# A change to a kernel

A Trainium2 kernel in raw Bass. Each change is traced through the code before it is run; then its result is given, and at the end why.

## The inputs

From the reference program:

~~~python
D_MODEL = 1024
BATCH = 1
SEQ = 1024
DEPTH = 1
DEC_BATCH = 8
DEC_SEQ = 4
PAST_LEN = 4096
PAGE_SIZE = 128
POOL_WINDOWS = (2, 4, 8, 16)
N_POOL_GROUPS = len(POOL_WINDOWS)
POOL_WIDTH = D_MODEL // 2
POOL_GROUP = POOL_WIDTH // N_POOL_GROUPS
POOL_HIST = max(POOL_WINDOWS) - 1
ATTN_GROUPS = ((128, 1), (512, 4), (2048, 16))
N_ATTN_GROUPS = len(ATTN_GROUPS)
HEAD_DIM = 64
HEADS_PER_GROUP = D_MODEL // 256
GROUP_WIDTH = HEADS_PER_GROUP * HEAD_DIM
ROPE_THETA = 10000.0
QB = 128
D_FF = 11 * D_MODEL // 4
CONV_W = 3
RMS_EPS = 1e-6
GATE_OFF = POOL_WIDTH + 3 * N_ATTN_GROUPS * GROUP_WIDTH
IN_WIDTH = GATE_OFF + 2 * D_MODEL
kernel_name = 'hybrid_pool_dilated_attn_convffn_step'
_drawn_inputs = setup_inputs
def setup_inputs(seed: int = 0) -> dict:
    key = jax.random.key(seed)
    ks = iter(jax.random.split(key, 32))
    def nrm(shape, scale):
        return scale * jax.random.normal(next(ks), shape, jnp.float32)
    wb = [min(w, PAST_LEN) for w, _ in ATTN_GROUPS]
    kvs = (DEPTH, DEC_BATCH)
    hd = (HEADS_PER_GROUP, HEAD_DIM)
    return {
        'x_prompt': nrm((BATCH, SEQ, D_MODEL), 1.0),
        'x_sample': nrm((DEC_BATCH, DEC_SEQ, D_MODEL), 1.0),
        'state_pool': nrm((DEPTH, DEC_BATCH, POOL_HIST, POOL_WIDTH), 1.0),
        'cache_k_w128': nrm(kvs + (wb[0],) + hd, 1.0),
        'cache_v_w128': nrm(kvs + (wb[0],) + hd, 1.0),
        'cache_k_w512': nrm(kvs + (wb[1],) + hd, 1.0),
        'cache_v_w512': nrm(kvs + (wb[1],) + hd, 1.0),
        'cache_k_w2048': nrm(kvs + (wb[2],) + hd, 1.0),
        'cache_v_w2048': nrm(kvs + (wb[2],) + hd, 1.0),
        'state_ffn_conv': nrm((DEPTH, DEC_BATCH, CONV_W - 1, 2 * D_FF), 1.0),
        'norm_mix_pre': 1.0 + nrm((DEPTH, D_MODEL), 0.05),
        'norm_mix_post': 1.0 + nrm((DEPTH, D_MODEL), 0.05),
        'norm_ffn_pre': 1.0 + nrm((DEPTH, D_MODEL), 0.05),
        'norm_ffn_post': 1.0 + nrm((DEPTH, D_MODEL), 0.05),
        'w_in': nrm((DEPTH, D_MODEL, IN_WIDTH), D_MODEL ** -0.5),
        'b_gate': nrm((DEPTH, 2 * D_MODEL), 0.1),
        'pool_w': nrm((DEPTH, N_POOL_GROUPS, POOL_GROUP, POOL_GROUP), POOL_GROUP ** -0.5),
        'pool_scale': 1.0 + nrm((DEPTH, POOL_WIDTH), 0.1),
        'w_branch_pool': nrm((DEPTH, POOL_WIDTH, D_MODEL), POOL_WIDTH ** -0.5),
        'w_branch_attn': nrm((DEPTH, GROUP_WIDTH, D_MODEL), GROUP_WIDTH ** -0.5),
        'w_out': nrm((DEPTH, D_MODEL, D_MODEL), D_MODEL ** -0.5),
        'ffn_w_up': nrm((DEPTH, D_MODEL, 2 * D_FF), D_MODEL ** -0.5),
        'ffn_conv_w': nrm((DEPTH, CONV_W, 2 * D_FF), CONV_W ** -0.5),
        'ffn_conv_b': nrm((DEPTH, 2 * D_FF), 0.02),
        'ffn_w_down': nrm((DEPTH, D_FF, D_MODEL), D_FF ** -0.5),
    }
def setup_inputs(seed=0):
    import zlib
    import numpy as np
    out = dict(_drawn_inputs(seed))
    spreads = {}
    factors = {'ffn_conv_b': 3.542}
    for name, (base, spread) in spreads.items():
        noise = np.random.default_rng([zlib.crc32(name.encode()), seed]).standard_normal(out[name].shape)
        drawn = base * np.exp(spread * noise) if base else spread * noise
        out[name] = __import__('jax').numpy.asarray(drawn.astype(out[name].dtype))
    for name, factor in factors.items():
        out[name] = (out[name] * factor).astype(out[name].dtype)
    return out
~~~

## The kernel

This version passes the check below. Parts that the changes do not touch are left out, as marked.

~~~python
from contextlib import ExitStack
import numpy as np
import concourse.bass as bass
from concourse import mybir
F32 = mybir.dt.float32
F32R = mybir.dt.float32r
ALU = mybir.AluOpType
ACT = mybir.ActivationFunctionType
AX_X = mybir.AxisListType.X
P = 128
D = 1024
KC = D // P
# ... lines 13 to 15 left out
T = TP + TS
# ... lines 17 to 30 left out
NTILE = 9
# ... lines 32 to 37 left out
U0 = NG * 8
# ... lines 39 to 47 left out
def constants():
# ... lines 49 to 52 left out
    both = np.concatenate([cos, -sin, sin], axis=1)
# ... lines 54 to 65 left out
    cnt = np.ones((P, 4, 16), np.float32)
# ... lines 67 to 69 left out
def build(nc, io):
    ctx = ExitStack()
    with ctx:
# ... lines 73 to 75 left out
        def at(offset):
            place = [base + offset]
            def sb(name, shape, dt=F32):
                t = nc.alloc_sbuf_tensor_at(name, shape, dt, offset=place[0])
                place[0] += -(-4 * int(np.prod(shape[1:])) // 64) * 64
                assert place[0] <= nc.sbuf_usable_end, name
                return t
            sb.end = lambda: place[0] - base
            return sb
# ... lines 85 to 94 left out
        rstd = sb("rstd", [P, 2, NTILE])
# ... lines 96 to 108 left out
        assert sb.end() == PNAT + 4 * D
# ... lines 110 to 123 left out
        xnat = sb("xnat", [P, NTILE, D])
# ... lines 125 to 140 left out
        sb = at(W_END)
        xr = [sb(f"xr{s}", [P, D]) for s in range(4)]
        hn = [sb(f"hn{s}", [P, D]) for s in range(2)]
        par_a = sb("par_a", [NPAR_A, P])
        par_b = sb("par_b", [NPAR_B, P])
        assert sb.end() <= ROPE
        Y = X_END
        sb = at(Y)
        poolT_hi = sb("poolT_hi", [P, 4, T], F32R)
        poolT_lo = sb("poolT_lo", [P, 4, T], F32R)
        Z = sb.end()
        merged = sb("merged", [P, KC, T])
        SPT = sb.end()
        sPT = sb("sPT", [P, NG, P])
        SPT_END = sb.end()
        sct = sb("sct", [P, NG, P])
        srow = sb("srow", [P, NG, 3, DH])
        snew = sb("snew", [P, NT, 2, DH])
        smp = [at(SAT_END)("smp0", [P, HK, 2 * TS], F32R), sb("smp1", [P, HK, 2 * TS], F32R)]
        assert QKV_END <= Z
        sb, sb_ = at(PNAT), at(SPT)
        vnat = [sb(f"vnat{s}", [P, GW]) for s in range(3)] + [sb_("vnat3", [P, GW])]
        assert sb.end() <= SAT_END and sb_.end() <= SPT_END
        sb = at(Z)
        vr = [sb(f"vr{s}", [P, GW]) for s in range(10)]
        QKT = sb.end()
        qkT = [sb(f"qkT{s}", [P, 4, P]) for s in range(3)]
        PM = sb.end()
        Pm = sb("Pm", [P, NH, 2 * P])
        PTm = sb("PTm", [P, NH, 2 * P])
        mask = sb("mask", [P, 3 * P])
        negm = sb("negm", [P, NH])
        ost = [sb(f"ost{s}", [P, OW]) for s in range(4)]
# ... lines 174 to 179 stand in the diff
        S_ = sb("S_", [P, NK])
        P_ = sb("P_", [P, NK])
        sq = sb("sq", [P, NT + 2, DH])
        sb = at(Y)
        sga = [sb(f"sga{s}", [P, T]) for s in range(2)]
        ba_stage = sb("ba_stage", [P, 2, D])
        ba_hi = sb("ba_hi", [P, 2, D], F32R)
        ba_lo = sb("ba_lo", [P, 2, D], F32R)
        assert sb.end() <= Z
        EW = 16 + TP + NB * 20
        sb = at(V)
        pext = sb("pext", [P, EW])
        psum_a = sb("psum_a", [P, EW])
        psum_b = sb("psum_b", [P, EW])
        zp = sb("zp", [P, T])
        zp_hi = sb("zp_hi", [P, T], F32R)
        zp_lo = sb("zp_lo", [P, T], F32R)
        pw_stage = sb("pw_stage", [P, 4, P])
        pw_hi = sb("pw_hi", [P, 4, P], F32R)
        pw_lo = sb("pw_lo", [P, 4, P], F32R)
        phist = sb("phist", [NB * HIST, PW])
        ptail = sb("ptail", [P, 4, HIST + TS])
        assert sb.end() <= Y
        sb = at(V)
        sg = sb("sg", [P, T])
        ct = sb("ct", [P, NG, OW])
        vt = [sb(f"vt{g}", [P, 1 if g == 0 else NT, GW]) for g in range(NG)]
        cnum = sb("cnum", [P, NG, GW])
        an = sb("an", [P, NTILE - 1, GW])
        cmx = sb("cmx", [P, NH])
        cd = sb("cd", [P, NG, NH])
        ce = sb("ce", [P, NG, NH])
        cwt = sb("cwt", [P, NG, NH])
# ... lines 213 to 217 left out
        wo_stage = [sb(f"wo_stage{k}", [P, D]) for k in range(4)]
        assert sb.end() <= Y
        BA_STAGE = Y + 2 * 4 * T
        wo_stage += [at(o)(f"wo_stage{4 + i}", [P, D]) for i, o in enumerate((BA_STAGE, BA_STAGE + 4 * D, TW, TW + 4 * D))]
        sb = at(HT)
        wo_hi = sb("wo_hi", [P, KC, D], F32R)
        wo_lo = sb("wo_lo", [P, KC, D], F32R)
# ... lines 225 to 227 left out
        mg_lo = at(Z)("mg_lo", [P, KC, T], F32R)
        row = at(PNAT)("row", [P, D])
        sb = at(Z + 4 * KC * T)
        gpost = sb("gpost", [P, D])
        gb2 = sb("gb2", [P, D])
        h2_hi, h2_f = at(Z)("h2_hi", [P, KC, T], F32R), at(Z)("h2_f", [P, KC, T])
# ... lines 234 to 236 left out
        xb = [at(XB + 4 * D * i)(f"xb{i}", [P, D]) for i in range(4)]
# ... lines 238 to 246 left out
        wd_hi = [sb("wd_hi0", [P, D], F32R), at(HT + 4 * HK * HALF)("wd_hi1", [P, D], F32R)]
        wd_lo = [sb("wd_lo0", [P, D], F32R), at(HT + 4 * HK * HALF + 4 * D)("wd_lo1", [P, D], F32R)]
# ... lines 249 to 252 left out
        wd_stage = [at(TW + 4 * D * i)(f"wd_stage{i}", [P, D]) for i in range(2)]
# ... lines 254 to 261 left out
        ws_sum = [at(XB + 4 * D + 4 * HK * P * i)(f"ws_sum{i}", [P, HK, P]) for i in range(4)]
        sb = at(XB + 3 * 4 * D)
# ... lines 264 to 267 left out
        sb = at(Z + 4 * KC * T)
# ... lines 269 to 273 left out
        for i, sb in ((2, at(Y)), (3, at(Z))):
            wd_stage.append(sb(f"wd_stage{i}", [P, D]))
            wd_hi.append(sb(f"wd_hi{i}", [P, D], F32R))
            wd_lo.append(sb(f"wd_lo{i}", [P, D], F32R))
# ... lines 278 to 280 left out
            assert sb.end() in (Y + 4 * HK * T, Z + 4 * HK * T)
        sb, sb_ = at(Y + 4 * HK * T), at(Z + 4 * HK * T)
        gfin = sb("gfin", [P, D])
        ytmp = [sb(f"ytmp{i}", [P, D]) for i in range(3)]
        fjunk = sb_("fjunk", [P, D])
        fsum = sb_("fsum", [TS, D])
# ... lines 287 to 289 left out
        PS = ctx.enter_context(nc.psum_tensor("PS", [P, 8, 512], F32))
# ... lines 291 to 295 left out
        x2s = nc.dram_tensor("x2s", (T, D), F32, kind="Internal").ap()
        xp, xs = io["x_prompt"][0], io["x_sample"].rearrange("b t d -> (b t) d")
        w_in = io["w_in"][0].rearrange("(k p) n -> p k n", p=P)
        w_bp = io["w_branch_pool"][0].rearrange("(k p) n -> p k n", p=P)
        w_ba = io["w_branch_attn"][0].rearrange("(k p) n -> p k n", p=P)
        w_out = io["w_out"][0].rearrange("(k p) n -> p k n", p=P)
        w_up = io["ffn_w_up"][0].rearrange("(k p) n -> p k n", p=P)
        w_dn = io["ffn_w_down"][0].rearrange("(k p) n -> k p n", p=P)
        yp, ys = io["y_prompt"][0], io["y_sample"].rearrange("b t d -> (b t) d")
        caches = [(io[f"cache_k_w{w}"][0].rearrange("b w h d -> b w (h d)"),
                   io[f"cache_v_w{w}"][0].rearrange("b w h d -> b w (h d)")) for w, _ in WINDOWS]
        outs = {(n, g, s): io[f"{n}{WINDOWS[g][0]}_{s}"][0].rearrange("b w h d -> b w (h d)")
# ... lines 308 to 340 left out
        pool_set = sem("pool_set")
# ... lines 342 to 347 left out
        gain_in = sem("gain_in")
# ... lines 349 to 351 left out
        hn_ready = [sem(f"hn_ready{n}") for n in range(2)]
        ht_turned = [sem(f"ht_turned{n}") for n in range(2)]
# ... lines 354 to 430 left out
        o_ss = sem("o_ss")
# ... lines 432 to 459 left out
        t_step, t_hi_done, t_lo_done, x2_out = a_scored, a_pT_lo, a_pv, a_pT
# ... lines 461 to 470 left out
        def _(sp):
# ... lines 472 to 475 left out
            def load_xr(n):
                if n >= 4:
                    sp.wait_ge(hn_ready[0], n - 3)
                if n < 8:
                    sp.dma_start(xr[n % 4][:, :], xp[n * P:n * P + P]).then_inc(xr_in[n % 4], 16)
                else:
                    sp.dma_start(xr[0][0:OWN, :], xp[LAST:TP]).then_inc(xr_in[0], 16)
                    sp.dma_start(xr[0][OWN:P, :], xs).then_inc(xr_in[0], 16)
# ... lines 484 to 507 left out
            sp.dma_start(rope[:, :, :], io["c_rope"]).then_inc(rope_in, 16)
# ... lines 509 to 516 left out
            def load_item(g, b):
# ... lines 518 to 522 left out
                sp.dma_start(qb[n % 2][:, :, :], zs[g, b * NT:b * NT + NT, 0:GW].partition_broadcast(P))\
# ... lines 524 to 571 left out
            sp.dma_start(pw_stage[:, :, :], io["pool_w"][0].rearrange("g c d -> c g d")).then_inc(phist_in, 16)
            sp.dma_start(phist[:, :], io["state_pool"][0].rearrange("b i c -> (b i) c")).then_inc(phist_in, 16)
# ... lines 574 to 596 left out
            def load_ga(i):
                for a in range(2):
                    c0 = GATE + D + (2 * i + a) * P
# ... lines 600 to 606 left out
            sp.dma_start(gpost[:, :], io["norm_mix_post"][0].partition_broadcast(P)).then_inc(gain_in, 16)
            sp.dma_start(gb2[:, :], io["norm_ffn_pre"][0].partition_broadcast(P)).then_inc(gain_in, 16)
# ... lines 609 to 622 left out
            ch = io["state_ffn_conv"][0].rearrange("b i (a f p) -> (b i) f a p", a=2, p=P)
# ... lines 624 to 641 left out
            for i, n in enumerate(ORDER):
# ... lines 643 to 646 left out
                if i + 4 < NTILE:
                    sp.wait_ge(hn_ready[1], i + 1)
                    load_x(i + 4)
            sp.wait_ge(pool_set, 2)
# ... lines 651 to 659 left out
            shift(io["pool_s"][0, :, 0:HIST - NT, :], io["state_pool"][0, :, NT:HIST, :])
# ... lines 661 to 681 left out
            sp.wait_ge(p_done, 7 * FC - 1 + U0)
            load_down(3)
            sp.wait_ge(p_done, 7 * FC + U0)
            sp.dma_start(gfin[:, :], io["norm_ffn_post"][0].partition_broadcast(P)).then_inc(gain_in, 16)
            def store_y(i):
                n = DOWN_ORDER[i]
                sp.wait_ge(y_ready, i + 1)
                dst, part = (ys, slice(0, TS)) if n == 8 else (yp[n * P:n * P + P], slice(0, P))
                sp.dma_start(dst, ytmp[i % 3][part, :]).then_inc(y_out[i % 3], 16)
            for q in range(NWD, len(DOWN)):
                load_down(q)
                if q == 8:
                    for i in range(2):
                        sp.wait_ge(act_out[i], 16 * (FC // 2))
                    for i in range(2):
                        rows = x2s[i * TP // 2:(i + 1) * TP // 2, :].rearrange("(n p) d -> p n d", p=P)
                        sp.dma_start(xnat[:, 4 * i:4 * i + 4, :], rows).then_inc(x_in[i], 16)
                    sp.dma_start(xnat[0:TS, 8, :], x2s[TP:T, :]).then_inc(x_in[2], 16)
                if q % FC == 8 and q > FC:
                    for x in range(3):
                        store_y(3 * (q // FC - 1) + x)
            for n in range(6, NTILE):
                store_y(n)
            for s in range(3):
                sp.wait_ge(y_out[s], 16 * 3)
            for s in range(3):
                sp.wait_ge(zr_out[s], zr_stored(2 * NTILE + 6 + s))
            sp.wait_ge(v_out, 16)
            for s in range(4):
                sp.wait_ge(vn_out[s], vn_stored(2, NU))
            sp.wait_ge(state_out, 16 * N_STATE)
            sp.wait_ge(cache_out, 16 * N_CACHE)
# ... lines 714 to 721 stand in the diff
                             (par_a[20:20 + 2 * FC, :], io["ffn_conv_b"][0].rearrange("(j p) -> j p", p=P)),
                             (par_a[20 + 2 * FC:NPAR_A, :], io["ffn_conv_w"][0, 2].rearrange("(j p) -> j p", p=P)),
                             (par_b[:, :], io["ffn_conv_w"][0, 0:2].rearrange("a (j p) -> (a j) p", p=P))):
                pool.dma_start(dst, src).then_inc(const_in, 16)
            def store_v(g, u):
                if u < NU:
                    pool.wait_ge(v_ready, g * NU + u + 1)
                else:
                    pool.wait_ge(s_step, 2 * g + 2)
                if u == NU:
                    pool.dma_start(zs[g, :, 2 * GW:QKV], vsm[0:TS, :]).then_inc(zsm_out, 16)
                elif g == 0:
                    pool.dma_start(outs["v", 0, "p"][0], vr[u][:, :]).then_inc(v_out, 16)
                else:
                    pool.dma_start(zv[g - 1, u * P:u * P + P, :], vnat[u % 4][:, :]).then_inc(vn_out[u % 4], 16)
                    if g == 2 or u >= 4:
                        r0 = u * P if g == 2 else (u - 4) * P
                        pool.dma_start(outs["v", g, "p"][0, r0:r0 + P, :], vnat[u % 4][:, :]).then_inc(vn_out[u % 4], 16)
            def store_qk(g, j):
                pool.wait_ge(rope_done, g * NTILE + j + 1)
                if j == 0:
                    pool.dma_start(zs[g, :, 0:2 * GW], zr[0][0:TS, :]).then_inc(zsm_out, 16)
                else:
                    pool.dma_start(keep_rows(outs["k", g, "p"][0], g, j - 1), zr[j % 3][:, GW:2 * GW]).then_inc(zr_out[j % 3], 16)
            def store_attn(g, u):
                n = g * NU + u
                pool.wait_ge(a_out, n + 1)
                pool.dma_start(rows_of(os_[g], g, u), ost[n % 4][:, :]).then_inc(ost_out[n % 4], 16)
            def sample_product(g, b):
                n = g * NB + b
                pool.wait_ge(sk_in[n % 2], 32 * (n // 2 + 1))
                k = kt[n % 2][:, 0:1, :].to_broadcast([P, NT, GW]) if g == 0 else kt[n % 2][:, :, :]
# ... lines 754 to 779 left out
            state(io["pool_p"][0, 0], pnat[0:HIST, :])
            for b in range(NB):
                state(io["pool_s"][0, b, HIST - NT:HIST, :], pnat[HIST + NT * b:HIST + NT * (b + 1), :])
# ... lines 783 to 798 left out
            def second_half(i):
                n = ORDER[i]
                a, b = max(n * P - HALF, 0), n * P + tile_of(n)[1] - HALF
                pool.wait_ge(t_step, U0 + 2 * HALF_TILES.index(i) + 2)
                pool.tensor_tensor(t_sum[3][:, :, a:b], t_sum[2][:, :, a:b], h1[:, 0:HK, a:b], ALU.subtract)
                pool.tensor_tensor(t_sum[4][:, :, a:b], h1[:, HK:KC, a:b], t_sum[2][:, :, a:b], ALU.subtract).then_inc(t_sums, 1)
            def low_t(count, n, b):
                pool.wait_ge(t_hi_done, U0 + count)
                pool.tensor_tensor(t_lo[n][:, :, b * BH:(b + 1) * BH], t_sum[n][:, :, b * BH:(b + 1) * BH],
                                   t_hi[n][:, :, b * BH:(b + 1) * BH].bitcast(F32), ALU.subtract).then_inc(t_sums, 1)
            for i in HALF_TILES[:3]:
                second_half(i)
            pool.wait_ge(x2_out, 16 * 7 + U0)
            pool.wait_ge(hn_ready[1], 7)
            sums(0)
            pool.wait_ge(o_mm, 9 + 2)
            pool.memset(chist[:, :, :], 0.0).then_inc(pool_set, 1)
            low_t(1, 2, 0)
            cp = io["conv_p"][0, 0].rearrange("i (a f p) -> i f a p", a=2, p=P)
            cs = io["conv_s"][0].rearrange("b i (a f p) -> (b i) f a p", a=2, p=P)
            def store(i, x, more=True):
                f = i * 2 + x
                pool.wait_ge(act_ready, f + 1)
                pool.dma_start(acts[bass.ds(f * P, P), :], cact[x][:, :]).then_inc(act_out[x], 16)
                if more:
                    sums(f + 2)
                pool.wait_ge(cnat_done, f + 1)
                pool.dma_start(cp[:, bass.ds(f, 1)].rearrange("r o a p -> r (o a) p"), cnat[0:2, :, :]).then_inc(cnat_out, 16)
                pool.dma_start(cs[:, bass.ds(f, 1)].rearrange("r o a p -> r (o a) p"), cnat[2:2 + 2 * NB, :, :])\
                    .then_inc(cnat_out, 16)
            sums(1)
            with pool.Fori(0, FC // 2 - 1) as i:
                for x in range(2):
                    store(i, x)
            for x in range(2):
                store(FC // 2 - 1, x, False)
        @block.tensor
# ... lines 836 to 843 stand in the diff
                pe.wait_ge(hn_ready[u], n + 1)
                pe.wait_ge(ht_done[u], n + 1)
                for c in range(KC):
                    last = pe.transpose(PS[:, bank + c // 4, (c % 4) * P:(c % 4 + 1) * P],
                                        tiles[s][:, c * P:(c + 1) * P], ident[:, :])
                last.then_inc(ht_turned[u], 1)
            def sample_rows(bank, w_hi, w_lo, width, k):
                passes = (((2 * TS, smp[k // HK][:, k % HK, :], w_hi), (TS, smp[k // HK][:, k % HK, 0:TS], w_lo)))
                for i, (rows, x, w) in enumerate(passes if k < KC - 1 else passes[::-1]):
                    last = pe.matmul(PS[0:rows, bank, 0:width], x, w[:, k, :], start=(k == 0 and i == 0), stop=(k == KC - 1 and i == 1))
                return last
            def v_slot(g, n):
                bank = n % 2
                if n >= 2:
                    pe.wait_ge(v_ready, g * NU + n - 1)
                else:
                    need(pe, rope_done, g * NTILE - 1 + n)
                if g == 0:
                    pe.wait_ge(ht_done[0], n + 1 + 2)
                for k in range(KC):
                    if n == 0:
                        pe.wait_ge(qw_lo, g * 16 + k + 1)
                    if n == NU:
                        last = sample_rows(bank, wv_hi, wv_lo, GW, k)
                        continue
                    for i, (x, w) in enumerate(((hT_hi, wv_hi), (hT_hi, wv_lo), (hT_lo, wv_hi))):
                        last = pe.matmul(PS[:, bank, 0:GW], tokens(x, 0, n, k), w[:, k, :],
                                         start=(k == 0 and i == 0), stop=(k == KC - 1 and i == 2))
                last.then_inc(v_done, 1)
            def qk_slot(g, j):
                bank = (j + 1) % 2
                if j >= 2:
# ... lines 876 to 1104 left out
            def turn_out(i):
                rows, bank = tile_of(ORDER[i])[1], 6 if i == 8 else 4 + 2 * (i % 2)
                pe.wait_ge(hn_ready[1], i + 1)
# ... lines 1108 to 1111 left out
                last.then_inc(ht_turned[1], 1)
# ... lines 1113 to 1182 left out
            for G in range(3):
                tiles = [(3 * G + x, (3 * G + x) % 4, x * P) for x in range(3)]
# ... lines 1185 to 1198 left out
                for f in range(FC - LATE):
                    pe.wait_ge(wd_lo_done, G * FC + f + 1)
                    for n, pair, t0 in [tiles[1], tiles[2], tiles[0]] if G == 0 else tiles:
                        if f == 0 and n == 0:
                            pe.wait_ge(c_out, 7 * FC + U0)
                        if f == 0 and n == 3:
                            pe.wait_ge(cnat_done, FC)
                        if f == 0 and n >= 4:
                            pe.wait_ge(f_free, n - 3)
                        mm = part(f, n, pair, t0)
                    mm.then_inc(wd_used, 1)
                    if G == 0 and f == 2:
                        turn_tails(FC - 1)
                late = [tiles[DOWN_ORDER[3 * G + x] - 3 * G] for x in range(3)]
                for x, (n, pair, t0) in enumerate(late):
                    for f in range(FC - LATE, FC):
                        pe.wait_ge(wd_lo_done, G * FC + f + 1)
                        mm = part(f, n, pair, t0)
                        if x == 2:
                            mm.then_inc(wd_used, 1)
                        elif f == FC - 1:
                            mm.then_inc(f_mm, 1)
        @block.scalar
        def _(act):
            def credit(s, n):
                act.nop().then_inc(s, n)
            credit(ss_done, 1)
            credit(sig_done, 1)
            def split_turned(u, n):
                t0, c0 = (TP, OWN) if n == 8 else (n * P, 0)
                bank = 2 + 2 * u + 2 * (n % 2)
                act.wait_ge(ht_turned[u], n + 1 + 2)
                act.activation(hT_hi[:, :, t0:t0 + P - c0],
                               PS[:, bank:bank + 2, :].rearrange("p b (c t) -> p (b c) t", t=P)[:, :, c0:P],
                               ACT.Copy).then_inc(ht_hi[u], 1)
                if n == 8:
                    for h in range(2):
# ... lines 1236 to 1242 stand in the diff
                act.wait_ge(xr_in[n % 4], 16 * (n // 4 + 1 + (n == 8)))
                act.wait_ge(ss_done, n + 1)
                act.activation(junk[:, :], xr[n % 4][:, :], ACT.Square, accum_out=ss[:, 0, n:n + 1]).then_inc(ss_done, 1)
                act.wait_ge(ss_done, n + 2)
                act.activation(rms[:, 0, n:n + 1], ss[:, 0, n:n + 1], ACT.Sqrt, bias=eps[:, 0:1], scale=1.0 / D)\
                   .then_inc(rms_done[0], 1)
            def split_qw(g, part, k):
                width, dst = ((GW, wv_hi), (2 * GW, wqk_hi))[part]
                act.wait_ge(qw_in[k % 4], g * 64 + 16 * (2 * part + k // 4 + 1))
                if k == 0:
                    need(act, (v_done, qk_done)[part], g * NTILE)
                act.activation(dst[:, k, :], qw_stage[k % 4][:, 0:width], ACT.Copy).then_inc(qw_hi, 1)
            def copy_v(g, n):
                if n == NU:
                    return
                act.wait_ge(v_done, g * NTILE + n + 1)
                if g:
                    need(act, vn_out[n % 4], vn_stored(g, n))
                act.activation((vnat[n % 4] if g else vr[n])[:, :], PS[:, n % 2, 0:GW], ACT.Copy).then_inc(v_ready, 1)
            def copy_turned(g, u):
                act.wait_ge(a_turned, g * NU + u + 1)
                act.activation(qkT[u % 3][:, :, :].rearrange("p c t -> p (c t)"), PS[:, 6 if g == 2 else 2, :],
                               ACT.Copy).then_inc(a_qkT, 1)
            def exps(g, u):
                n = g * NU + u
                lo = 0 if has_prev(g, u) else P
                act.wait_ge(a_negm, n + 1)
                for h in range(NH):
                    last = act.activation(Pm[:, h, lo:2 * P], Pm[:, h, lo:2 * P], ACT.Exp,
                                          bias=negm[:, h:h + 1], scale=SCALE,
                                          accum_out=ost[n % 4][:, GW + NH + h:GW + NH + h + 1])
                last.then_inc(a_exp, 1)
            def probs_out(g, u):
                n = g * NU + u
                b0 = 0 if has_prev(g, u) else 1
                act.wait_ge(a_pT, n + 1)
                need(act, a_pv, n)
                if g == 2:
                    act.activation(PTm[:, :, P:2 * P], PS[:, 5, :].rearrange("p (h k) -> p h k", h=NH), ACT.Copy).then_inc(a_pT_lo, 1)
                else:
                    act.activation(PTm[:, 0:2, b0 * P:2 * P], PS[:, 5, :].rearrange("p (h k) -> p h k", h=2)[:, :, b0 * P:2 * P],
                                   ACT.Copy).then_inc(a_pT_lo, 1)
            def beat(g, j):
                if 0 <= j - 4 < NU:
                    probs_out(g, j - 4)
                if 0 <= j - 2 < NU:
                    copy_turned(g, j - 2)
                if 0 <= j - 3 < NU:
                    exps(g, j - 3)
# ... lines 1292 to 1297 stand in the diff
                split_qw(0, 0, k)
            square(2)
            split_turned(0, 1)
            for n in range(NTILE):
                if n + 3 < NTILE:
                    square(n + 3)
                if n + 2 < NTILE:
                    split_turned(0, n + 2)
                if n < KC:
                    split_qw(0, 1, n)
                copy_v(0, n)
            act.wait_ge(par_turned, 1)
            act.activation(cols[:, :], PS[:, 6, 0:NPAR_A + NPAR_B], ACT.Copy).then_inc(par_done, 1)
            def split_tw(pair, s, kc):
                act.wait_ge(tw_in[s], pair * 16 + 16)
                act.wait_ge(tp_done[s], pair)
                act.activation(tw_hi[s][:, 0:kc, :], tw_stage[s][:, 0:kc, :], ACT.Copy).then_inc(tw_hi_done, 1)
            def pool_ext(m):
                s = m % 2
                act.wait_ge(tp_done[s], m // 2 + 1)
                act.wait_ge(pool_hist_t, 1)
                if m:
                    act.wait_ge(p_zp, m)
                act.activation(pext[:, 16:16 + 2 * BW], PS[:, 3 * s:3 * s + 2, 0:BW], ACT.Copy)
                act.activation(pext[:, 16 + 2 * BW:16 + TP], PS[:, 3 * s + 2, 0:BW - TS], ACT.Copy)
                act.activation(pext[:, 16 + TP:EW].rearrange("p (b t) -> p b t", t=20)[:, :, 16:20],
                               PS[:, 3 * s + 2, BW - TS:BW].rearrange("p (b t) -> p b t", t=NT), ACT.Copy)
                act.activation(pext[:, 16 + TP:EW].rearrange("p (b t) -> p b t", t=20)[:, :, 1:16],
                               PS[:, 6, m * P:m * P + NB * HIST].rearrange("p (b t) -> p b t", t=HIST), ACT.Copy)
                act.activation(ptail[:, m, :], PS[:, 3 * s + 2, BW - TS - HIST:BW], ACT.Copy).then_inc(p_ext, 1)
            def pool_hi(m):
                act.wait_ge(p_zp, m + 1)
                if m:
                    act.wait_ge(p_mm, m)
                act.activation(zp_hi[:, :], zp[:, :], ACT.Copy).then_inc(p_hi, 1)
            def pool_scaled(m):
# ... lines 1334 to 1340 left out
                act.activation(poolT_hi[:, m, :], PS[:, bank:bank + 3, 0:BW], ACT.Copy,
# ... lines 1342 to 1362 left out
            act.activation(pw_hi[:, :, :], pw_stage[:, :, :], ACT.Copy).then_inc(pw_split, 1)
            act.wait_ge(s_negm, 1)
            act.activation(P_[:, :], S_[:, :], ACT.Exp, bias=snm[:, 0:1], scale=SCALE, accum_out=sden[:, 0:1]).then_inc(s_exp, 1)
            for m in range(4):
# ... lines 1367 to 1371 left out
                if m == 0:
                    act.wait_ge(s_turned, 2)
                    act.activation(sPT[:, :, :].rearrange("p g k -> p (g k)"), PS[:, 7, 0:NG * P], ACT.Copy).then_inc(s_pT_out, 1)
            pool_scaled(3)
            act.wait_ge(pool_hist_t, 2)
            act.activation(pnat[:, :], PS[0:HIST + TS, 7, :], ACT.Copy).then_inc(p_nat, 1)
# ... lines 1378 to 1396 left out
            def attn_turned(i):
                act.wait_ge(c_turned, i + 1)
                act.activation(attnT_hi[:, :, 2 * i * P:2 * (i + 1) * P].rearrange("p c (x t) -> p c x t", x=2),
                               PS[:, 7, :].rearrange("p (x c t) -> p c x t", x=2, c=2), ACT.Copy).then_inc(c_hi, 1)
            def split_wo(k):
# ... lines 1402 to 1405 left out
                act.activation(wo_hi[:, k, :], wo_stage[k][:, :], ACT.Copy).then_inc(wo_hi_done, 1)
# ... lines 1407 to 1415 left out
            act.activation(ba_hi[:, :, :], ba_stage[:, :, :], ACT.Copy).then_inc(ba_split, 1)
            attn_turned(3)
            act.wait_ge(c_turned, 4 + 1)
            act.activation(attnT_hi[:, :, TP:T], PS[:, 7, 0:2 * TS].rearrange("p (c t) -> p c t", c=2), ACT.Copy).then_inc(c_hi, 1)
            for j in range(1, KC):
# ... lines 1421 to 1423 left out
                if j == KC - 2:
                    act.wait_ge(tp_done[0], PAIR_UP)
                    act.wait_ge(sum_done, KC - 2)
                    act.activation(mg_first[:, 0:KC - 2, :], merged[:, 0:KC - 2, 0:P], ACT.Copy).then_inc(mg_hi_done, 1)
            for k in range(KC):
                split_wo(k)
            def split_merged(i):
                t0, rows = tile_of(ORDER[i])
                act.wait_ge(o_mm, i + 1)
                act.activation(mg_hi[i % 2][:, :, 0:rows], merged[:, :, t0:t0 + rows], ACT.Copy).then_inc(mg_hi_done, 1)
            def post_norm(i):
# ... lines 1435 to 1439 left out
                else:
                    act.wait_ge(ht_turned[1], i + 2)
                act.activation(row[0:rows, :], PS[0:rows, 2 * (i % 2):2 * (i % 2) + 2, :].rearrange("p b n -> p (b n)"), ACT.Square,
                               accum_out=pss[0:rows, 0, n:n + 1]).then_inc(o_ss, 1)
                act.wait_ge(o_ss, i + 1)
                act.activation(prms[0:rows, 0, n:n + 1], pss[0:rows, 0, n:n + 1], ACT.Sqrt, bias=eps[0:rows, 0:1],
                               scale=1.0 / D).then_inc(o_rms, 1)
            def pre_norm(i):
# ... lines 1448 to 1452 left out
                act.activation(rms[0:rows, 1, n:n + 1], ss[0:rows, 1, n:n + 1], ACT.Sqrt, bias=eps[0:rows, 0:1],
                               scale=1.0 / D).then_inc(rms_done[1], 1)
            def out_turned(i):
# ... lines 1456 to 1458 left out
                act.wait_ge(ht_turned[1], i + 1 + 2)
                both = PS[:, bank:bank + 2, :].rearrange("p b (c t) -> p (b c) t", t=P)
                if front:
                    act.activation(h1[:, :, t0:t0 + front], both[:, :, 0:front], ACT.Copy)
                    act.activation(h2_hi[:, 0:HK, t0:t0 + front], both[:, 0:HK, 0:front], ACT.Copy)
                act.activation(h2_hi[:, HK:KC, t0:t0 + rows], both[:, HK:KC, 0:rows], ACT.Copy).then_inc(ht_hi[1], 1)
            def split_weights(q, slot, src):
                if not isinstance(q, int) or q >= 4:
                    act.wait_ge(p_done, q + (U0 - 3))
                act.activation(wr_hi[slot][:, :, :], src, ACT.Copy).then_inc(w_hi, 1)
# ... lines 1469 to 1474 left out
            def split_t(n, b):
                act.activation(t_hi[n][:, :, b * BH:(b + 1) * BH], t_sum[n][:, :, b * BH:(b + 1) * BH], ACT.Copy).then_inc(t_hi_done, 1)
            act.wait_ge(sum_done, KC)
            act.activation(mg_first[:, KC - 2:KC, :], merged[:, KC - 2:KC, 0:P], ACT.Copy).then_inc(mg_hi_done, 1)
# ... lines 1479 to 1498 left out
            act.activation(p1[:, :, :], PS[:, 2:4, 0:BH], ACT.Copy).then_inc(u_out, 1)
# ... lines 1500 to 1507 left out
            def split_down(q):
# ... lines 1509 to 1513 left out
                act.activation(wd_hi[slot][:, :], wd_stage[slot][:, :], ACT.Copy)
                act.activation(as_hi[slot][:, 0:wide], as_stage[slot][:, 0:wide], ACT.Copy).then_inc(wd_hi_done, 1)
# ... lines 1516 to 1522 left out
            def tails(f):
                act.wait_ge(ctail_t, f)
                for a in range(2):
                    act.activation(ctail[a][:, 0:2], cext[a][:, TP:TP + 2], ACT.Copy)
                    act.activation(ctail[a][:, 2:2 + 2 * NB].rearrange("p (b t) -> p b t", t=2),
                                   cext[a][:, 2 + TP:CW_].rearrange("p (b t) -> p b t", t=6)[:, :, 4:6], ACT.Copy).then_inc(ctail_done, 1)
# ... lines 1529 to 1532 left out
            def tails_out(f):
                act.wait_ge(ctail_t, f + 1)
                act.wait_ge(cnat_out, f * 32)
                act.activation(cnat[:, :, :].rearrange("p a c -> p (a c)"), PS[0:2 + 2 * NB, 7, 0:2 * P], ACT.Copy).then_inc(cnat_done, 1)
            def up(f, r, first=False, last=False):
                if not first:
# ... lines 1539 to 1542 left out
                    act.activation(p1[:, :, :], PS[:, 2:4, 0:BH], ACT.Copy).then_inc(u_out, 1)
# ... lines 1544 to 1574 left out
            for G in range(3):
                for q in range(max(G * FC + 2, 4), min((G + 1) * FC + 2, len(DOWN))):
                    split_down(q)
                for x in range(3):
                    i = 3 * G + x
                    n = DOWN_ORDER[i]
                    pair = n % 4
                    rows = tile_of(n)[1]
                    src = PS[0:rows, 2 * pair:2 * pair + 2, :].rearrange("p b n -> p (b n)")
                    if n == 8:
                        act.wait_ge(t_step, U0 + 12)
                        src = fsum[:, :]
                    elif x < 2:
                        act.wait_ge(f_mm, 2 * G + x + 1)
                    else:
                        act.wait_ge(wd_used, (G + 1) * FC)
                    act.activation(fjunk[0:rows, :], src, ACT.Square, accum_out=pss[0:rows, 1, n:n + 1]).then_inc(o_ss, 1)
                    act.wait_ge(o_ss, 9 + i + 1)
                    act.activation(prms[0:rows, 1, n:n + 1], pss[0:rows, 1, n:n + 1], ACT.Sqrt, bias=eps[0:rows, 0:1],
                                   scale=1.0 / D).then_inc(o_rms, 1)
        @block.vector
        def _(dve):
            def credit(s, n):
                dve.nop().then_inc(s, n)
            credit(ht_done[0], 2)
            credit(ht_done[1], 2)
            credit(tw_lo_done, 2)
            credit(c_lo, 1)
            credit(merge_done, 1)
            credit(c_done, 1)
            credit(o_x2, 2)
            def reciprocals(u, part, lo, hi):
                dve.wait_ge(rms_done[u], part)
                dve.reciprocal(rstd[:, u, lo:hi], rms[:, u, lo:hi]).then_inc(rstd_done[u], 1)
# ... lines 1609 to 1615 stand in the diff
                dve.wait_ge(ht_hi[u], n + 3 if n == 8 else n + 1)
                bank = 2 + 2 * u + 2 * (n % 2)
                last = dve.tensor_tensor(hT_lo[:, :, t0:t0 + P - c0],
                                  PS[:, bank:bank + 2, :].rearrange("p b (c t) -> p (b c) t", t=P)[:, :, c0:P],
                                  hT_hi[:, :, t0:t0 + P - c0].bitcast(F32), ALU.subtract)
                if n == 8:
                    for h in range(2):
                        last = dve.tensor_tensor(smp[h][:, :, TS:2 * TS], PS[:, bank + h, :].rearrange("p (c t) -> p c t", t=P)[:, :, c0:P],
                                                 smp[h][:, :, 0:TS].bitcast(F32), ALU.subtract)
                last.then_inc(ht_done[u], 1)
            def norm(n):
                reciprocals(0, n + 1, n, n + 1)
                scale(0, n, hn, gb)
            def low_qw(g, part, k):
                width, hi, lo = ((GW, wv_hi, wv_lo), (2 * GW, wqk_hi, wqk_lo))[part]
                dve.wait_ge(qw_hi, g * 16 + 8 * part + k + 1)
                dve.tensor_tensor(lo[:, k, :], qw_stage[k % 4][:, 0:width], hi[:, k, :].bitcast(F32),
                                  ALU.subtract).then_inc(qw_lo, 1)
            def rotate(g, j):
                slot, bank, row = g * NTILE + j, (j + 1) % 2, g * NU + j - 1 if j else NG * NU
                z = PS[:, bank, :]
                dve.wait_ge(qk_done, slot + 1)
                if j >= 3:
                    need(dve, a_turned, g * NU + j - 3)
                elif g:
                    dve.wait_ge(a_turned, (g - 1) * NU + j + 6)
                if j == 3:
                    dve.wait_ge(zsm_out, 32 * (g + 1))
                need(dve, zr_out[j % 3], zr_stored(slot - 3))
                need(dve, rope_done, slot)
                rows = P if j else 2 * TS
                z, t1, t2 = z[0:rows], rt1[0:rows, :], rt2[0:rows, :]
                dve.tensor_tensor(t1.rearrange("p (h c) -> p h c", c=32), z.rearrange("p (h c) -> p h c", c=32),
# ... lines 1649 to 1714 left out
            dve.wait_ge(gain_in, 16)
# ... lines 1716 to 1732 left out
            dve.wait_ge(ht_turned[0], 9 + 2)
# ... lines 1734 to 1934 left out
            def renorm(i):
# ... lines 1936 to 1938 left out
                dve.reciprocal(rstd[0:rows, 1, n:n + 1], rms[0:rows, 1, n:n + 1]).then_inc(rstd_done[1], 1)
                dve.wait_ge(rstd_done[1], i + 1)
                dve.scalar_tensor_tensor(row[0:rows, :], xb[i % 4][0:rows, :], rstd[0:rows, 1, n:n + 1], gb2[0:rows, :],
                                         ALU.mult, ALU.mult).then_inc(hn_ready[1], 1)
            steps = [0]
            def out_turned(i):
# ... lines 1945 to 1955 left out
                dve.tensor_tensor(t_sum[1][:, :, a:b], y12, h1[:, 0:HK, a:b], ALU.subtract).then_inc(t_step, 1)
# ... lines 1957 to 1960 left out
                dve.wait_ge(t_step, steps[0] + U0 + 1)
                dve.tensor_tensor(t_sum[2][:, :, a:b], y22, t_sum[1][:, :, a:b], ALU.subtract).then_inc(t_step, 1)
                dve.wait_ge(t_step, steps[0] + U0 + 2)
# ... lines 1964 to 1976 left out
            def second_half(i):
                n = ORDER[i]
                a, b = max(n * P - HALF, 0), n * P + tile_of(n)[1] - HALF
                dve.wait_ge(t_step, U0 + 2 * HALF_TILES.index(i) + 2)
# ... lines 1981 to 1983 left out
            dve.wait_ge(gain_in, 48)
# ... lines 1985 to 2009 left out
            dve.wait_ge(pool_set, 2)
# ... lines 2011 to 2109 left out
                    low_down(0)
                c22(f)
                if not last:
                    low_weights(f * 7 + 9, (7 * r + 9) % 4, ws_sum[1][:, :, :])
            up(0, 0, first=True)
            dve.wait_ge(x2_out, 16 * NTILE + U0)
            with dve.Fori(0, (FC - 2) // 4) as i:
                for r in range(1, 5):
                    up(i * 4 + r, r % 4, pair=(i * 2 + (r - 1) // 2, (r - 1) % 2))
            up(FC - 1, (FC - 1) % 4, last=True, pair=(FC // 2 - 1, 0))
            low_down(1)
            c12(FC - 1)
            near(FC - 1, 1)
            low_down(2)
            far(FC - 1, 1)
            near(FC - 1, 0)
            low_down(3)
            far(FC - 1, 0)
            gated_up(FC // 2 - 1, 1)
            dve.wait_ge(gain_in, 64)
            for G in range(3):
                for q in range(max(G * FC + 2, 4), min((G + 1) * FC + 2, len(DOWN))):
                    low_down(q)
                for x in range(3):
                    i = 3 * G + x
                    n = DOWN_ORDER[i]
                    pair = n % 4
                    rows = tile_of(n)[1]
                    src = PS[0:rows, 2 * pair:2 * pair + 2, :].rearrange("p b n -> p (b n)")
                    if n == 8:
                        dve.wait_ge(f_mm, 2 * G + x + 1)
                        dve.tensor_copy(fsum[:, :], PS[TS:2 * TS, 2 * pair:2 * pair + 2, :].rearrange("p b n -> p (b n)")).then_inc(t_step, 1)
# ... lines 2142 to 2148 stand in the diff
                    dve.wait_ge(o_rms, 9 + i + 1)
                    dve.reciprocal(prstd[0:rows, 1, n:n + 1], prms[0:rows, 1, n:n + 1]).then_inc(f_step, 1)
                    dve.wait_ge(f_step, i + 1)
                    dve.wait_ge(f_free, i + 1)
                    if n % 4 == 0:
                        dve.wait_ge(x_in[n // 4], 16 * (4 if n == 0 else 3))
                    dve.scalar_tensor_tensor(ytmp[x][0:rows, :], ytmp[x][0:rows, :], prstd[0:rows, 1, n:n + 1], xnat[0:rows, n, :],
                                             ALU.mult, ALU.add).then_inc(y_ready, 1)
_OUT = [("y_prompt", (1, TP, D)), ("y_sample", (NB, NT, D)), ("pool_p", (1, 1, HIST, PW)), ("pool_s", (1, NB, HIST, PW))]
for _w, _ in WINDOWS:
    for _n in "kv":
        _OUT += [(f"{_n}{_w}_p", (1, 1, min(_w, TP), NH, DH)), (f"{_n}{_w}_s", (1, NB, _w, NH, DH))]
_OUT += [("conv_p", (1, 1, 2, 2 * F)), ("conv_s", (1, NB, 2, 2 * F))]
def kernel(**inputs):
    import concourse.bacc as bacc
    from concourse.bass_utils import run_bass_kernel_spmd
    nc = bacc.Bacc("TRN2", target_bir_lowering=False, num_devices=1)
    arrays = {name: np.ascontiguousarray(a) for name, a in {**inputs, **constants()}.items()}
    io = {name: nc.dram_tensor(f"in_{name}", a.shape, mybir.dt.from_np(a.dtype), kind="ExternalInput").ap()
          for name, a in arrays.items()}
    io.update({name: nc.dram_tensor(f"out_{name}", shape, F32, kind="ExternalOutput").ap() for name, shape in _OUT})
    build(nc, io)
    r = run_bass_kernel_spmd(nc, [{f"in_{name}": a for name, a in arrays.items()}], core_ids=[0])
    return tuple(r.results[0][f"out_{name}"] for name, _ in _OUT)
~~~

## The check

Each version is built for the chip and then run in the instruction-level simulator with its race detector on. The run must end, and the outputs must be finite and agree with the reference within bounds. A version can fail by a data race, a semaphore race, a deadlock, NaN or inf, wrong values, a read of memory that it has not written, or a refusal by the build. The simulator fills memory that was never written with NaN and refuses most reads of bytes that still belong to an earlier tile. The race detector takes semaphore waits and drains, with what follows from them, as order. Queue order serves between TensorE's matmuls and transposes, except in the row-tile case below; on another engine it does not order a compute instruction's write after an earlier compute instruction's read, whatever the distance. It also counts as data races, when nothing orders them, two engines on one PSUM bank and 32-partition quadrant, reads included; two matmuls from different row tiles of one tiling mode into one bank and quadrant; and two Pool instructions in which different Q7 cores both read or both write the same 16 partitions, the cores being counted from each operand's start partition. A wait on an engine's compute instruction covers its earlier compute instructions. Most reads of SBUF or PSUM bytes last written under another tensor's name are refused, padding included.

## Change 1, to the kernel above

~~~diff
--- before.py
+++ after.py
@@ -174,6 +174,7 @@
         assert sb.end() <= Z + 4 * KC * T
         sb = at(PM)
         gb = sb("gb", [P, D])
+        gb_row, ones = at(Z + 4 * KC * T + 2048)("gb_row", [1, D]), at(Z - 640)("ones", [1, P])
         junk = sb("junk", [P, D])
         NK = NG * P + NT + 2
         sb = at(Z)
@@ -714,8 +715,9 @@
             sp.wait_ge(cnat_out, 32 * FC)
         @block.gpsimd
         def _(pool):
+            pool.memset(ones[:, :], 1.0)
             pool.memset(eps[:, :], EPS).then_inc(pool_set, 1)
-            pool.wait_ge(gain_in, 16)
+            pool.wait_ge(hn_ready[0], 1)
             for dst, src in ((mask[:, :], io["c_mask"].rearrange("p b k -> p (b k)")), (smask[:, :], io["c_smask"]), (count[:, :, :], io["c_count"]),
                              (par_a[0:16, :], io["b_gate"][0].rearrange("(j p) -> j p", p=P)),
                              (par_a[16:20, :], io["pool_scale"][0].rearrange("(j p) -> j p", p=P)),
@@ -836,8 +838,12 @@
         def _(pe):
             def credit(s, n):
                 pe.nop().then_inc(s, n)
-            for s in ht_turned:
-                credit(s, 2)
+            pe.wait_ge(gain_in, 16)
+            pe.wait_ge(pool_set, 1)
+            for b in range(2):
+                spread = pe.matmul(PS[:, 6 + b, :], ones[:, :], gb_row[:, b * 512:(b + 1) * 512], start=True, stop=True)
+            spread.then_inc(ht_turned[0], 2)
+            credit(ht_turned[1], 2)
             credit(s_pv, 3)
             credit(o_mm, 2)
             def turn_tile(u, tiles, n, s, bank):
@@ -1236,7 +1242,7 @@
                         act.activation(smp[h][:, :, 0:TS], PS[:, bank + h, :].rearrange("p (c t) -> p c t", t=P)[:, :, c0:P],
                                        ACT.Copy).then_inc(ht_hi[u], 1)
             act.dma_start(ident[:, :], io["c_ident"]).then_inc(ident_in, 16)
-            act.dma_start(gb[:, :], io["norm_mix_pre"][0].partition_broadcast(P)).then_inc(gain_in, 16)
+            act.dma_start(gb_row[:, :], io["norm_mix_pre"][0:1, :]).then_inc(gain_in, 16)
             act.wait_ge(pool_set, 1)
             act.activation(rms[:, 0, 0:1], eps[:, 0:1], ACT.Sqrt)
             def square(n):
@@ -1292,6 +1298,8 @@
             square(0)
             for k in range(4):
                 split_qw(0, 0, k)
+            act.wait_ge(ht_turned[0], 2)
+            act.activation(gb[:, :], PS[:, 6:8, :].rearrange("p b n -> p (b n)"), ACT.Copy)
             square(1)
             split_turned(0, 0)
             for k in range(4, KC):
@@ -1609,7 +1617,8 @@
                 dve.wait_ge(rstd_done[u], part)
             def scale(u, n, tiles, gain):
                 dve.wait_ge(ht_turned[u], n + 1)
-                dve.scalar_tensor_tensor(tiles[n % 2][:, :], xr[n % 4][:, :] if u == 0 else xnat[:, n, :], rstd[:, u, n:n + 1], gain[:, :],
+                factors = PS[:, 6:8, :].rearrange("p b n -> p (b n)") if n == 0 else gain[:, :]
+                dve.scalar_tensor_tensor(tiles[n % 2][:, :], xr[n % 4][:, :] if u == 0 else xnat[:, n, :], rstd[:, u, n:n + 1], factors,
                                          ALU.mult, ALU.mult).then_inc(hn_ready[u], 1)
             def low(u, n):
                 t0, c0 = (TP, OWN) if n == 8 else (n * P, 0)
@@ -2142,7 +2151,10 @@
                         dve.wait_ge(t_step, U0 + 11)
                         dve.tensor_tensor(fsum[:, :], src, fsum[:, :], ALU.add).then_inc(t_step, 1)
                         src = fsum[:, :]
-                    dve.wait_ge(o_ss, 9 + i + 1)
+                    if n < 8:
+                        dve.wait_ge(o_ss, 9 + i + 1)
+                    else:
+                        dve.wait_ge(t_step, U0 + 12)
                     if G:
                         dve.wait_ge(y_out[x], 16 * G)
                     dve.tensor_tensor(ytmp[x][0:rows, :], src, gfin[0:rows, :], ALU.mult).then_inc(f_free, 1)
~~~

### Trace

1. The hunks, in order.
 - Allocation: `gb_row` [1, D] at Z + 4·KC·T + 2048 and `ones` [1, P] at Z − 640, both SBUF. `gb` stays at PM.
 - Pool: a memset of `ones` precedes the `eps` memset, and the wait before the constant loads moves from `gain_in` 16 to `hn_ready[0]` 1.
 - PE: waits on `gain_in` 16 and `pool_set` 1, two matmuls into banks 6 and 7, and +2 on `ht_turned[0]` from the second in place of a nop credit.
 - ACT: the DMA fetches one row into `gb_row`.
 - ACT: after `square(0)` and four `split_qw`, a wait on `ht_turned[0]` 2 and a copy of banks 6 and 7 into `gb`.
 - DVE `scale`: for n == 0 the gain comes from `PS[:, 6:8, :]`.
 - DVE tail: for n == 8 the `o_ss` wait becomes `t_step` U0 + 12.

2. Placement of the new tensors. T = 1024 + 32 = 1056, so 4·KC·T = 33,792 bytes, and SPT = Z + 33,792. `gb_row` covers SPT + 2048 to SPT + 6144. There `sct` runs from SPT + 1536 to 3072, `srow` to 5376 and `snew` to 7424. These are sample-phase buffers; the lines that first write them are left out, as are the early residents of both addresses. `ones` covers Z − 640 to Z − 128; the value of QKV_END is left out, and only `assert QKV_END <= Z` is printed. No fault can be derived from these lines.

3. Are the matmul operands written before they are read? `gb_row` is filled by the only printed early `gain_in` increment, 16, and PE waits for 16. `ones` is memset before `eps` on Pool; `pool_set` 1 comes from the later `eps` memset, and a wait on an engine's compute instruction covers its earlier compute instructions. Both reads are ordered. Shapes: one contraction partition, 128 stationary columns, 512 fp32 moving columns; each output is exactly one 2 KiB bank, as the Trainium skill's PSUM page requires. `start=True, stop=True` on each gives one complete group per bank. Product 1.0·gain adds nothing else.

4. Do the semaphore totals still agree? `gain_in`: 16 from `gb_row`, then `gpost` and `gb2` make 48, `gfin` makes 64; the DVE waits 16, 48 and 64 match. `ht_turned[0]`: `spread` gives 2, then tile n gives n + 3. `split_turned(0, 0)` waits for 3 and DVE `scale(0)` for 1, which only `spread` can meet. All its printed increments are PE's, in sequence, so the thresholds keep their meaning. `ht_turned[1]` retains its nop credit of 2.

5. Can the start deadlock? PE needs Pool's first two memsets and ACT's DMA, both issued without a PE dependence. `scale(0)` needs `spread` and `rms_done[0]` 1 from `square(0)`, which runs ahead of ACT's new wait. Pool's `hn_ready[0]` 1 comes from `scale(0)`. No cycle appears there. PE's `turn_tile(0)` follows `hn_ready[0]` 1 and ACT's copy needs only count 2, so neither waits on the other.

6. Is `gb` complete before its first SBUF reader? `scale(1)` is that reader, since n == 0 takes PSUM. It follows `reciprocals(0, 2, 1, 2)`, which waits for `rms_done[0]` 2. That increment is in `square(1)`, after the `gb` copy on ACT. A wait on the Sqrt covers the earlier copy. Closed by `act.activation(gb[:, :], ...)` standing above `square(1)`.

7. Is the DVE operand form legal? `scale(0)` reads `xr[0]` from SBUF, the two banks from PSUM, and a pointer scalar `rstd`. The PSUM page allows one PSUM tensor input for VectorE, pointer scalars not counted. The form is legal.

8. Who else touches banks 6 and 7 at that time? There are two readers. ACT runs:
 - `square(0)`, raising `rms_done[0]` to 1;
 - `split_qw(0, 0, 0..3)`, each waiting for `qw_in[k]` 16;
 - `act.wait_ge(ht_turned[0], 2)`;
 - the Copy out of `PS[:, 6:8, :]`, partitions 0–127.

 DVE runs the reciprocal after `rms_done[0]` 1, waits for `rstd_done[0]` 1 and `ht_turned[0]` 1, then reads the same two banks over the same partitions. Both streams are released by `spread`. Does anything place one read after the other?

9. DVE before ACT would need ACT to wait for something that follows `scale(0)`, such as `hn_ready[0]` 1 or `ht_turned[0]` 3. The printed wait is 2, already met by `spread`; `turn_tile(0)`, which waits for `hn_ready[0]`, brings 3. ACT before DVE would need DVE to wait for something after the Copy. The Copy has no `then_inc`, and the next ACT increments, in `square(1)`, serve `scale(1)` only. `rms_done[0]` 1 precedes the Copy.

10. Could the `qw_in` waits supply the order? `split_qw(0, 0, k)` waits for the first load of each `qw_stage` slot. If those loads were issued behind `load_xr(4)`, its `hn_ready[0]` 1 would order the Copy after `scale(0)`. The SP lines that issue the loads are left out. The first four slots are fresh, so the printed code gives no reason for their loads to wait, but the point stays open. On the printed lines the reads are unordered.

11. Does read against read matter? The PSUM page counts ScalarE and VectorE reads of one bank and quadrant among the collisions, and the check counts reads as well. Here all four quadrants of both banks are shared. Four splits between `square(0)` and the Copy give DVE some time, but elapsed time is not a semaphore order.

12. Later PE writes to banks 6 and 7: `turn_tile(2)` waits for `ht_done[0]` 3, hence `low(0, 0)`, hence ACT's `split_turned(0, 0)`, which stands after the Copy. Any PE write issued after that is ordered behind both readers; the printed `par_turned` consumer is after the tile loop, while the exact PE write line is left out.

13. The tail. For n == 8 both ACT's Square and DVE's multiply read `fsum` in SBUF, after `t_step` U0 + 12 from the add. These two SBUF reads do not conflict. PSUM is read only by DVE for that tile, and for n < 8 the `o_ss` wait still separates ACT's and DVE's reads of one bank. `f_free` is needed by PE up to n − 3 = 5, all from earlier groups, so the early release harms nothing. The final multiply-add still waits for `o_rms` 9 + i + 1.

14. Weighing: semaphore counts, operand legality and the tail hold. The fault that the printed lines show is the unordered pair of step 9: ACT's copy to `gb` and DVE's `scale(0)` on banks 6 and 7. It arises at the very start, ahead of any output. Only a hidden dependence through the `qw` loads would close it. A PSUM bank data race is the forecast.

Verdict before the run: it fails with a data race (chance of passing: 15 in 100).

### Result

The version failed with a data race.

~~~text
PsumBankConflict: PSUM bank conflict (core 0): Activation READ(PS) and the earlier DVE READ(PS) both use PSUM bank 6, partitions 0-31, and nothing orders them: the earlier instruction is DVE instruction #2 and engine Activation is only synchronized with DVE instructions through #0.
Prior Instruction I-10350 : DVE TensorScalarPtr wait:S[ht_turned0]>=1 out=[dt.float32@hn0_100_set:[[1024, 128], [1, 1024]]] in=[dt.float32@xr0_96_set:[[1024, 128], [1, 1024]], dt.float32@rstd_56_set:[[18, 128], [1, 1]], dt.float32@PS_set+3072:[[4096, 128], [1, 1024]]] op0=AluOpType.mult reverse0=False op1=AluOpType.mult reverse1=False apply_transpose=False is_tensor_scalar_addr=False is_scalar_tensor_tensor=True is_tensor_tensor_scan=False negate_second_output=False  update:S[hn_ready0]++1
Current Instruction I-8729 : ACT Activation wait:S[ht_turned0]>=2 out=[dt.float32@gb_138_set:[[1024, 128], [1, 1024]]] in=[dt.float32@PS_set+3072:[[4096, 128], [1, 1024]], 0, 1, 0] func=ActivationFunctionType.Copy 
~~~

## Trying a fix

Step 9 found this fault. The message's earlier instruction, DVE TensorScalarPtr updating `hn_ready0`, is `scale(0)`; the Activation waiting for `ht_turned0` 2 is the copy into `gb`. Neither wait orders their reads of bank 6. The copy must wait for `hn_ready[0]` 1, which keeps tile 0 on PSUM.

~~~diff
--- before.py
+++ after.py
@@ -1300,4 +1300,5 @@
                 split_qw(0, 0, k)
             act.wait_ge(ht_turned[0], 2)
+            act.wait_ge(hn_ready[0], 1)
             act.activation(gb[:, :], PS[:, 6:8, :].rearrange("p b n -> p (b n)"), ACT.Copy)
             square(1)
~~~

`hn_ready[0]` 1 completes only after `scale(0)` has read both banks. Its `rms_done[0]` 1 comes from `square(0)`, ahead of the new wait, so no cycle appears. The next increment needs `square(1)`, behind the copy, so the count is safe and no total changes. The remaining risk is a left-out PE write to bank 6 before the copy, or a left-out resident of the bytes of `gb_row` or `ones`. A pass is likely. Chance of passing: 83 in 100.

The patched version passed the check.

The run confirms that the wait on `hn_ready[0]` clears the conflict and brings no deadlock; the patched version was not run on a chip. It cures the fault; the copy, and the ACT work queued behind it, now waits until `scale(0)` is done. The `ht_turned[0]` wait kept above it is now implied. The risks that the forecast named in left-out lines did not show, but no run tested the tail or the placements alone.

## Why change 1 failed

The rule is that two engines, reads included, may not use one PSUM bank and 32-partition quadrant unless something orders them. It comes from the check, and the Trainium skill's PSUM page agrees. Before the change the gain went by DMA straight into `gb` in SBUF, so neither engine read PSUM for it.

A chip can be harmed: that page gives colliding ScalarE and VectorE reads wrong data and a `PSUM_COLLISION` error. Whether the two reads overlap in time on a chip was not run.

The trace in hindsight. The forecast was right, and steps 8 and 9 decided it.

Step 10 rested on left-out SP lines; the message settles its doubt, since ACT is synchronized with DVE only through #0, so no `qw_in` wait supplied the order. Step 2 (early residents of the `gb_row` and `ones` bytes) and step 12 (the next PE write to bank 6) also leaned on left-out lines. The patched version keeps those placements, and the check accepted them. It likewise keeps the tail change of step 13. No second fault was named.

To carry over. When a change lets two engines access one PSUM bank and quadrant, even if both only read, check that a chain of waits, direct or through other instructions, places one access after the other. Waiting on the same producer leaves the two reads unordered.
